# A change to a kernel

A Trainium2 kernel in Tile for eight cores. Each change is traced through the code before it is run; then its result is given, and at the end why.

## The inputs

From the reference program:

~~~python
D_MODEL = 1024
BATCH = 1
SEQ = 512
DEPTH = 1
D_MIX = D_MODEL
D_CONV = D_MIX // 2
D_ATTN = D_MIX - D_CONV
CONV_WIDTH = 3
CONV_GROUPS = 8
HEAD_DIM = 64
V_DIM = 2 * HEAD_DIM
N_HEADS = D_ATTN // V_DIM
Q_WIDTH = N_HEADS * 2 * HEAD_DIM
D_IN = 3 * D_CONV + 2 * Q_WIDTH + N_HEADS * V_DIM
Q_BLOCK = 128
N_EXPERT_GROUPS = 4
EXPERTS_PER_GROUP = 8
TOP_K = 2
D_EXPERT = D_MODEL // 2
EPS = 1e-6
kernel_name = "hymba_conv_diffattn_hmoe_layer"
_drawn_inputs = setup_float32
def setup_float32(seed: int = 0) -> dict:
    key = jax.random.key(0)
    ks = jax.random.split(key, 20)
    f32 = jnp.float32
    G, E, F = N_EXPERT_GROUPS, EXPERTS_PER_GROUP, D_EXPERT
    def nrm(k, shape, scale):
        return jax.random.normal(k, shape, f32) * scale
    return {
        "x": nrm(ks[0], (BATCH, SEQ, D_MODEL), 1.0),
        "attn_norm_g": 1.0 + nrm(ks[1], (DEPTH, D_MODEL), 0.02),
        "w_in": nrm(ks[2], (DEPTH, D_MODEL, D_IN), D_MODEL ** -0.5),
        "conv_w": nrm(ks[3], (DEPTH, CONV_WIDTH, D_CONV), CONV_WIDTH ** -0.5),
        "conv_out_g": 1.0 + nrm(ks[4], (DEPTH, D_CONV), 0.02),
        "q_norm_g": 1.0 + nrm(ks[5], (DEPTH, HEAD_DIM), 0.02),
        "k_norm_g": 1.0 + nrm(ks[6], (DEPTH, HEAD_DIM), 0.02),
        "lambda_q1": nrm(ks[7], (DEPTH, HEAD_DIM), 0.1),
        "lambda_k1": nrm(ks[8], (DEPTH, HEAD_DIM), 0.1),
        "lambda_q2": nrm(ks[9], (DEPTH, HEAD_DIM), 0.1),
        "lambda_k2": nrm(ks[10], (DEPTH, HEAD_DIM), 0.1),
        "attn_subln_g": 1.0 + nrm(ks[11], (DEPTH, V_DIM), 0.02),
        "w_out": nrm(ks[12], (DEPTH, D_MIX, D_MODEL), D_MIX ** -0.5),
        "ffn_norm_g": 1.0 + nrm(ks[13], (DEPTH, D_MODEL), 0.02),
        "w_router_group": nrm(ks[14], (DEPTH, D_MODEL, G), D_MODEL ** -0.5),
        "w_router_expert": nrm(ks[15], (DEPTH, D_MODEL, G * E), D_MODEL ** -0.5),
        "w_exp_gate": nrm(ks[16], (DEPTH, G, E, D_MODEL, F), D_MODEL ** -0.5),
        "w_exp_up": nrm(ks[17], (DEPTH, G, E, D_MODEL, F), D_MODEL ** -0.5),
        "w_exp_down": nrm(ks[18], (DEPTH, G, E, F, D_MODEL), F ** -0.5),
    }
def setup_float32(seed=0):
    import zlib
    import numpy as np
    out = dict(_drawn_inputs(seed))
    spreads = {}
    factors = {'conv_out_g': 9.578,
     'q_norm_g': 2.965,
     'k_norm_g': 3.057,
     'lambda_q2': 4.067,
     'lambda_k2': 6.71,
     'attn_subln_g': 11.789,
     'lambda_q1': 8.0,
     'lambda_k1': 8.0,
     'ffn_norm_g': 5.679}
    for name, (base, spread) in spreads.items():
        noise = np.random.default_rng([zlib.crc32(name.encode()), seed]).standard_normal(out[name].shape)
        drawn = base * np.exp(spread * noise) if base else spread * noise
        out[name] = __import__('jax').numpy.asarray(drawn.astype(out[name].dtype))
    for name, factor in factors.items():
        out[name] = (out[name] * factor).astype(out[name].dtype)
    return out
def setup_inputs():
    return {k: jnp.asarray(v).astype(jnp.bfloat16) for k, v in setup_float32(0).items()}
~~~

## The kernel

This version passes the check below. Parts that the changes do not touch are left out, as marked.

~~~python
import numpy as np
import ml_dtypes
import concourse.bass as bass
from concourse.replica_groups import get_cc_xor_peer_info
from concourse import mybir
F32 = mybir.dt.float32
BF = mybir.dt.bfloat16
AF = mybir.ActivationFunctionType
OP = mybir.AluOpType
AX = mybir.AxisListType
G = [list(range(8))]
EPS = 1e-6
CAP = 64
ORD = [0, 2, 1, 3]
# ... lines 15 to 36 left out
def kernel(tc, ins, outs):
    nc = tc.nc
    V, A, PE, PO, SP = nc.vector, nc.scalar, nc.tensor, nc.gpsimd, nc.sync
# ... lines 40 to 45 left out
    wd = ins["w_exp_down"][0, 0]
    ctab = nc.inline_tensor(_consts(), name="ctab")
    ttab = nc.inline_tensor(_thr(), name="ttab")
    pid = SP.partition_id()
# ... lines 50 to 54 left out
    with ExitStack() as es:
        P = es.enter_context(tc.sbuf_pool(name="main", bufs=1))
        ew = es.enter_context(tc.sbuf_pool(name="ew", bufs=1))
        att_cm = tc.sbuf_pool(name="att", bufs=1)
        S = att_cm.__enter__()
# ... lines 60 to 68 left out
        A.dma_start(out=idt[:], in_=ctab[:, 0:128])
        A.dma_start(out=va[:], in_=ins["attn_norm_g"][0].rearrange("(k p) -> k p", p=128))
        for t in range(4):
            SP.dma_start(out=xs[:, t, :], in_=x[t * 128:(t + 1) * 128, :])
        for kk in range(0, 8, 4):
            for j in range(3):
                SP.dma_start(out=W[:, kk:kk + 4, 128 * j:128 * j + 128], in_=wv[:, kk:kk + 4, bass.ds(1536 + 512 * j + head * 128, 128)])
        for j in range(3):
            SP.dma_start(out=W[:, :, 384 + 64 * j:448 + 64 * j], in_=wv[:, :, bass.ds(512 * j + pid * 64, 64)])
        cst = P.tile([128, 736], BF, name="cst")
        woC = P.tile([128, 4, 1024], BF, name="woC")
        def ldC(c):
            SP.dma_start(out=woC[:, c, :], in_=w_out[0:512, :].rearrange("(r c q) d -> c r q d", c=4, q=16)[c])
        woA = P.tile([128, 4, 1024], BF, name="woA")
        def ldA(i):
            SP.dma_start(out=woA[:, 2 * i:2 * i + 2], in_=w_out[512 + 256 * i:768 + 256 * i, :].rearrange("(h p) d -> p h d", p=128))
        ldC(0)
        vb_ = S.tile([10, 128], BF, name="vb_")
        SP.dma_start(out=vb_[0:8, :], in_=ins["ffn_norm_g"][0].rearrange("(k p) -> k p", p=128))
        for i, nme in enumerate(("q_norm_g", "k_norm_g")):
            SP.dma_start(out=vb_[8 + i:9 + i, :].rearrange("p (j d) -> p j d", j=2), in_=ins[nme][0:1, :].unsqueeze(1).broadcast_to((1, 2, 64)))
        ldC(1)
        vec2 = S.tile([4, 2, 64], BF, name="vec2")
        SP.dma_start(out=vec2[0:3], in_=ins["conv_w"][0, :, bass.ds(pid * 64, 64)].unsqueeze(1).broadcast_to((3, 2, 64)))
        SP.dma_start(out=vec2[3:4], in_=ins["conv_out_g"][:, bass.ds(pid * 64, 64)].unsqueeze(1).broadcast_to((1, 2, 64)))
        thr = P.tile([128, 2], F32, name="thr")
        SP.dma_start(out=thr[:], in_=ttab[bass.ds(pid, 1)].rearrange("o p c -> (o p) c"))
        ldC(2)
        ldC(3)
        ldA(0)
        lq = S.tile([128, 4, 64], BF, name="lq")
        for j, n in enumerate(["lambda_q1", "lambda_k1", "lambda_q2", "lambda_k2"]):
            SP.dma_start(out=lq[:, j, :], in_=ins[n][0:1, :].broadcast_to((128, 64)))
        gs = P.tile([128, 128], BF, name="gs")
# ... lines 103 to 117 stand in the diff
        Wu = [WU[:, e] for e in range(4)]
        def ldw(i, halves=(0, 1)):
            e = i // 2
            t_, s_ = ((Wg, wg), (Wu, wu))[i % 2]
            for f in halves:
                SP.dma_start(out=t_[e][:, 4 * f:4 * f + 4, :], in_=s_[e].rearrange("(k p) f -> p k f", p=128)[:, 4 * f:4 * f + 4, :])
        def gate(i, src, f=0):
            e = i // 2
            PO.tensor_copy((Wg, Wu)[i % 2][e][0:1, 4 * f, 0:1], src)
        identb = idt[:]
        ut = cst[:, 0:128]
        onesb = cst[:, 128:256]
        identf = P.tile([128, 128], F32, name="identf")
        PO.tensor_copy(identf[:], idt[:])
        o64 = S.tile([128, 128], F32, name="o64")
        PO.memset(o64[:], 0.0)
        PO.memset(o64[0:64, 0:64], 1.0 / 64)
        PO.memset(o64[64:128, 64:128], 1.0 / 64)
        epst = P.tile([128, 1], F32, name="epst")
        PO.memset(epst[:], EPS)
        uT = S.tile([128, 258], F32, name="uT")
        PO.memset(uT[0:64, 0:2], 0.0)
        kq = S.tile([128, 128], F32, name="kq")
        PO.iota(kq[:], pattern=[[1, 128]], base=0, channel_multiplier=-1, allow_small_or_imprecise_dtypes=True)
# ... lines 142 to 148 stand in the diff
        kO = S.tile([128, 256], F32, name="kO")
        vO = S.tile([128, 256], F32, name="vO")
        kP = P.tile([128, 256], F32, name="kP")
        vP = P.tile([128, 256], F32, name="vP")
        rA = P.tile([128, 2, 8, 32], BF, name="rA")
        rC = P.tile([128, 4, 128], BF, name="rC")
        mA = P.tile([128, 2, 8, 2, 16], BF, name="mA")
        mC = P.tile([64, 8, 2, 4, 16], BF, name="mC")
        gf = P.tile([128, 10], F32, name="gf")
        gwr = P.tile([128, 4, 2, 36], F32, name="gwr")
        ps_cm = tc.psum_pool(name="ps1", bufs=1)
        Q = ps_cm.__enter__()
        if True:
            def bank(tag, bufs=1, dt=F32, n=512):
                return Q.tile([128, n], dt, name=tag, tag=tag, bufs=bufs)
            def warm(n, dst):
                for i in range(n):
                    PE.matmul(dst, z[:, 0:128], z[:], start=True, stop=True)
            dum = bank("sps", bufs=2)
            warm(4, dum[:])
            PE.matmul(dum[:], z[:, bass.ds(pb * 128, 128)], z[:], start=True, stop=True)
            vp = Q.tile([128, 8], BF, name="vp", tag="tp", bufs=2)
# ... lines 171 to 175 left out
            xT = S.tile([128, 8, 512], BF, name="xT")
            xh = S.tile([128, 8, 512], BF, name="xh")
            xl = S.tile([128, 8, 512], BF, name="xl")
            for t in range(4):
                tp = Q.tile([128, 8, 128], BF, name="tp", tag="tp", bufs=2) if t < 2 else Q.tile([128, 8, 128], BF, name="tp", tag=("cps", "bps")[t - 2], bufs=1)
                for k in range(8):
# ... lines 182 to 190 stand in the diff
                if k % 3 == 2:
                    A.activation(xh[:, k, :], xT[:, k, :], AF.Identity, scale=gT[:, k:k + 1])
                else:
                    V.tensor_scalar(xh[:, k, :], xT[:, k, :], gT[:, k:k + 1], None, op0=OP.mult)
            for t in range(4):
                A.activation(junk[:], xs[:, t, :], AF.Square, scale=1.0 / 32, accum_out=sx[:, t:t + 1])
            rx = S.tile([128, 4], F32, name="rx")
            rstd(rx[:], sx[:], 1.0)
            for k in range(8):
                V.scalar_tensor_tensor(xl[:, k, :], xT[:, k, :], gT[:, k:k + 1], xh[:, k, :], op0=OP.mult, op1=OP.subtract)
            ex = S.tile([128, 4], F32, name="ex")
            V.tensor_scalar(ex[:], sx[:], EPS, EPS, op0=OP.add, op1=OP.mult)
            exq = S.tile([128, 2, 1], F32, name="exq")
            V.tensor_copy(exq[:], ex[:].rearrange("p (t b) -> p t b", b=2)[:, :, bass.ds(vb, 1)])
            rxq = S.tile([128, 2, 1], F32, name="rxq")
            V.tensor_copy(rxq[:], rx[:].rearrange("p (t b) -> p t b", b=2)[:, :, bass.ds(vb, 1)])
            rx2 = S.tile([128, 4], F32, name="rx2")
            V.tensor_tensor(rx2[:], rx[:], rx[:], OP.mult)
            qkv = [bank("qkv0"), bank("qkv1")]
            def projq(xx, first, last, ks=range(8)):
                for k in ks:
                    for t in range(2):
                        PE.matmul(qkv[t][:, 0:384], xx[:, k, bass.ds(pb * 128 + 256 * t, 128)], W[:, k, 0:384], start=(first and k == 0), stop=(last and k == 7))
            cps = bank("cps")
            bps = bank("bps")
            cdst = (cps[:, 0:256], bps[:, 0:256], cps[:, 256:512])
            def convp(j, xx, first, last):
                c0 = 384 + 64 * j
                for k in range(8):
                    for h in range(2):
                        PE.matmul(cdst[j][64 * h:64 * h + 64, :], W[:, k, c0:c0 + 64], xx[:, k, 256 * h:256 * h + 256],
                                  start=(first and k == 0), stop=(last and k == 7), skip_group_check=True)
            projq(xh, True, False)
            projq(xl, False, True, range(6))
            vp2 = Q.tile([128, 10], BF, name="vp2", tag="tp", bufs=2)
            PE.transpose(vp2[:], vb_[:], idt[0:10, 0:10])
            V.tensor_copy(gf[:], vp2[:])
            vp3 = Q.tile([128, 4], BF, name="vp3", tag="tp", bufs=2)
# ... lines 229 to 232 left out
            V.scalar_tensor_tensor(gqk[:], gf[:, 8:9], 0.125, gf[:, 9:10], op0=OP.mult, op1=OP.mult)
            projq(xl, False, True, range(6, 8))
            convp(0, xh, True, False)
            convp(0, xl, False, True)
            lp = S.tile([128, 2, 64], F32, name="lp")
            lqv = lq[:].rearrange("p (j i) d -> p i j d", i=2)
            bm = S.tile([128, 2, 4, 64], F32, name="bm")
            PO.tensor_copy(bm[:, 0], rx2[:].unsqueeze(2).broadcast_to((128, 4, 64)))
            PO.tensor_copy(bm[:, 1], ex[:].unsqueeze(2).broadcast_to((128, 4, 64)))
            for j in range(2):
                PO.tensor_scalar(mask[:, 256 + 128 * j:384 + 128 * j], kq[:], thr[:, j:j + 1], -1e30, op0=OP.is_gt, op1=OP.mult)
            PO.tensor_tensor(lp[:], lqv[:, 0], lqv[:, 1], OP.mult)
# ... lines 245 to 251 stand in the diff
            for t in range(2):
                A.activation(sq[:, t], qkv[t][:, 0:256], AF.Square, scale=0.125)
                V.tensor_reduce(ss[:, t], sq[:, t].rearrange("p (c d) -> p c d", c=4), AX.X, OP.add)
            for t in range(2):
                A.activation(ss[:, t], ss[:, t], AF.Ln, bias=exq[:, t])
            A.activation(ss[:], ss[:], AF.Exp, scale=-0.5)
            for t in range(2):
                V.tensor_scalar(vO[:, 128 * t:128 * t + 128], qkv[t][:, 256:384], rxq[:, t], None, op0=OP.mult)
            def normed(c0):
                for t in range(2):
                    V.tensor_tensor(kn[:, t, 64 * c0:64 * c0 + 128].rearrange("p (c d) -> p c d", d=64), qkv[t][:, 64 * c0:64 * c0 + 128].rearrange("p (c d) -> p c d", d=64),
                                    ss[:, t, c0:c0 + 2].unsqueeze(2).broadcast_to((128, 2, 64)), OP.mult)
            normed(2)
            normed(0)
            tk = Q.tile([128, 256], F32, name="tpk", tag="tp", bufs=2)
            for t in range(2):
                PE.transpose(tk[:, 128 * t:128 * t + 128], kn[:, t, 128:256], identf[:])
            u0 = S.tile([128, 256], F32, name="u0")
            A.copy(u0[:], cps[:, 0:256])
            A.activation(kO[:], tk[:], AF.Identity, scale=gqk[:])
            tq = Q.tile([128, 256], F32, name="tpq", tag="tp", bufs=2)
            for t in range(2):
                PE.transpose(tq[:, 128 * t:128 * t + 128], kn[:, t, 0:128], identf[:])
            qT = S.tile([128, 256], F32, name="qT")
            V.tensor_copy(qT[:], tq[:])
            c1_cm = tc.collective(replica_groups=G, shared_outs=[kP[:], vP[:], rC[:], rA[:]], sems=4)
            cc = c1_cm.__enter__()
            for arm in tc.SwitchCoreId([ET.Pool], n=128):
                pi = get_cc_xor_peer_info(arm.logical, 1, node_id_4=arm.node_id_4)
                for d_, s_, sm in ((kP, kO, cc.sems[0]), (vP, vO, cc.sems[1])):
                    cc.remote_dma(d_[:], s_[:], remote_sem=sm, pid=pi.peer_pid, routing_id=pi.peer_routing_id, dma_engine_mask=pi.peer_dma_mask)
# ... lines 283 to 292 stand in the diff
            A.activation(ls[:], ls[:], AF.Exp)
            nlam = S.tile([128, 1], F32, name="nlam")
            V.scalar_tensor_tensor(nlam[:], ls[:, 1:2], -0.2, ls[:, 0:1], op0=OP.add, op1=OP.subtract)
            for w, o, n in zip(wrs, (0, 4), (4, 32)):
                PO.tensor_tensor(gwr[:, :, :, o:o + n], w[:].rearrange("p j (k c) -> p j k c", k=2), wrg[:].unsqueeze(3).broadcast_to((128, 4, 2, n)), OP.mult)
            ps_ = S.tile([128, 2, 768], F32, name="p_")
            nm = S.tile([128, 4], F32, name="nm")
            l = S.tile([128, 4], F32, name="l")
            offs = [(0, 256), (256, 512)]
            sps = {}
            def score(t, c, who):
                if who == 0:
                    sps[t, c] = bank("sps", bufs=2) if t == 0 else bank("tp", bufs=2)
                for b in range(t + 1):
                    PE.matmul(sps[t, c][:, 256 * b + 128 * who:256 * b + 128 * who + 128], qT[64 * c:64 * c + 64, 128 * t:128 * t + 128],
                              (kO, kP)[who][64 * c:64 * c + 64, 128 * b:128 * b + 128], start=True, stop=True, skip_group_check=True)
            def smax(t, c):
                o, n = offs[t]
                j = 2 * t + c
                V.tensor_tensor_reduce(ps_[:, c, o:o + n], sps[t, c][:, 0:n], mask[:, 512 - n:512], scale=-1.0, scalar=3e38, op0=OP.add, op1=OP.min, accum_out=nm[:, j:j + 1])
                A.activation(ps_[:, c, o:o + n], ps_[:, c, o:o + n], AF.Exp, bias=nm[:, j:j + 1], scale=-1.0, accum_out=l[:, j:j + 1])
            el = S.tile([128, 2], F32, name="el")
            def mkdg(t):
                rl = S.tile([128, 1], F32, name="rl%d" % t)
                V.reciprocal(rl[:], l[:, 2 * t + 1:2 * t + 2])
                V.scalar_tensor_tensor(rl[:], rl[:], nlam[:], l[:, 2 * t:2 * t + 1], op0=OP.mult, op1=OP.mult)
                o, n = offs[t]
                V.scalar_tensor_tensor(ps_[:, 0, o:o + n], ps_[:, 1, o:o + n], rl[:], ps_[:, 0, o:o + n], op0=OP.mult, op1=OP.add)
                V.scalar_tensor_tensor(el[:, t:t + 1], l[:, 2 * t:2 * t + 1], EPS, l[:, 2 * t:2 * t + 1], op0=OP.mult, op1=OP.mult)
            rb = bps[:, 256:512]
            for h in range(2):
# ... lines 324 to 336 stand in the diff
            smax(0, 0)
            smax(0, 1)
            smax(1, 0)
            smax(1, 1)
            V.tensor_tensor(uT[:, 2:258], u0[:], cps[:, 256:512], OP.mult)
# ... lines 342 to 346 left out
            V.scalar_tensor_tensor(y[:], uT[:, 1:257], vT2[:, 1:2], y[:], op0=OP.mult, op1=OP.add)
            V.scalar_tensor_tensor(y[:], uT[:, 0:256], vT2[:, 0:1], y[:], op0=OP.mult, op1=OP.add)
            V.tensor_tensor(y[:], y[:], bps[:, 0:256], OP.mult)
            ysq = S.tile([128, 256], F32, name="ysq")
            pts = {}
            def amat(t):
                o, n = offs[t]
                pt = bank("sps", bufs=2)
                for kb in range(n // 128):
                    PE.transpose(pt[:, 128 * kb:128 * kb + 128], ps_[:, 0, o + 128 * kb:o + 128 * kb + 128], identf[:])
                pts[t] = pt
            on, ops = {}, {}
            def pv(t):
                n = offs[t][1]
                op = bank("tp", bufs=2)
# ... lines 362 to 364 left out
            def subln(t):
# ... lines 366 to 371 left out
                V.scalar_tensor_tensor(on[t][:], ops[t][:, 0:128], so[:], g8[:], op0=OP.mult, op1=OP.mult)
            def tpo(t):
                oT = bank("sps", bufs=2)
                PE.transpose(oT[:, 0:128], on[t][:], identf[:])
                oTv = oT[:, 0:128].rearrange("p (s q) -> p s q", q=16)
                A.copy(mA[:, 0, :, t, :], oTv)
# ... lines 378 to 386 stand in the diff
            amat(0)
            A.copy(pT[0][:], pts[0][:, 0:256])
            amat(1)
            pv(0)
# ... lines 391 to 397 stand in the diff
            subln(1)
            A.activation(ry[:], ms[:, 0:256], AF.Ln)
            A.activation(ry[:], ry[:], AF.Exp, scale=-0.5)
            V.scalar_tensor_tensor(y[:], y[:], vT2[:, 3:4], ry[:], op0=OP.mult, op1=OP.mult)
            tpo(0)
# ... lines 403 to 406 left out
            for h in range(2):
                A.copy(mv(h, 0), yv[h])
                V.tensor_tensor(mv(h, 1), yv[h], mv(h, 0), OP.subtract)
            warm(7, bank("qkv1")[:])
            gate(2, mC[0:1, 7, 1, 3, 15:16], 1)
            ldw(2, (1,))
            ldw(3)
            s1, s2 = cc.sems[2:4]
            i2 = cc.remote_dma_broadcast_einops(rA[:], mA[:].rearrange("p l s t q -> p l s (t q)"), remote_sem=s2, rearrange="R p l S f -> S p l R f")
            i1 = cc.remote_dma_broadcast_einops(rC[:], mC[:].rearrange("p s l a q -> p s (l a q)"), remote_sem=s1, rearrange="R (c q) S f -> S (R q) c f", sizes={"q": 16})
            cc.wait_inc(s2, i2, acquire=[rA[:]])
            cc.wait_inc(s1, i1, acquire=[rC[:]])
            c1_cm.__exit__(None, None, None)
        att_cm.__exit__(None, None, None)
        ed = es.enter_context(tc.sbuf_pool(name="ed", bufs=1, reuse_waits="tile"))
        WD = ed.tile([128, 4, 4, 1024], BF, name="WD")
        Wd = [WD[:, e] for e in range(4)]
        hown = P.tile([128, 512], F32, name="hown")
        hb = P.tile([128, 512], BF, name="hb")
        hl_ = P.tile([128, 512], BF, name="hl_")
        ev = [P.tile([128, 4, 512], BF, name="ev%d" % h) for h in range(2)]
        cmb = P.tile([64, 8, 5], F32, name="cmb")
        cb = P.tile([128, 4, 5], F32, name="cb")
        with tc.sbuf_pool(name="own", bufs=1) as S:
            hp = [bank("cps"), bank("qkv1")]
# ... lines 432 to 461 left out
            fs = bank("qkv0")[:, 0:1]
# ... lines 463 to 467 left out
            PE.matmul(fs, ff[:], sh[:], start=True, stop=True)
# ... lines 469 to 472 left out
            V.tensor_scalar(pen[:], lg[:, 0:4], gm[:], -1e30, op0=OP.is_lt, op1=OP.mult)
            M = S.tile([64, 32], F32, name="M")
            V.tensor_tensor(M[:].rearrange("p (g e) -> p g e", g=4), lg[:, 4:36].rearrange("p (g e) -> p g e", g=4), pen[:].unsqueeze(2).broadcast_to((64, 4, 8)), OP.add)
# ... lines 476 to 479 left out
            V.tensor_scalar(ng[:, 1:2], m8[:, 0:1], -1.0, r64, op0=OP.mult, op1=OP.mult)
            V.tensor_scalar(ng[:, 0:1], gm[:], -1.0, r64, op0=OP.mult, op1=OP.mult)
# ... lines 482 to 488 left out
            V.tensor_copy(cmb[:, :, 4], r64.broadcast_to((64, 8)))
            V.tensor_tensor_reduce(ee[:], ee[:], mk[:], scale=1.0, scalar=0.0, op0=OP.mult, op1=OP.add, accum_out=den[:, 1:2])
            V.tensor_tensor(den[:, 2:3], den[:, 0:1], den[:, 1:2], OP.mult)
            V.reciprocal(den[:, 2:3], den[:, 2:3])
            V.tensor_scalar(cmb[:, :, 0:4], ee[:].rearrange("p (s e) -> p s e", e=4), den[:, 2:3], None, op0=OP.mult)
            gate(4, cmb[0:1, 7, 3:4], 1)
# ... lines 495 to 508 stand in the diff
                inc = 0
                for h in range(2):
                    inc += cc.remote_dma_broadcast_einops(ev[h][:], hb[64 * h:64 * h + 64, :], remote_sem=s1, repeat="R (a q) f -> S (R q) a f", sizes={"a": 4})
                i2 = cc.remote_dma_broadcast_einops(cb[:], cmb[:], remote_sem=s2, rearrange="R (a q) S e -> S (R q) a e", sizes={"a": 4})
                cc.wait_inc(s1, inc, acquire=[ev[0][:], ev[1][:]])
                cc.wait_inc(s2, i2, acquire=[cb[:]])
        ps_cm.__exit__(None, None, None)
        with tc.sbuf_pool(name="moe", bufs=1) as S, tc.psum_pool(name="ps3", bufs=1) as Q:
            with tc.issue_after(last_exp.ins):
# ... lines 518 to 520 left out
            pp = Q.tile([128, 4, 4], F32, name="pp", tag="w", bufs=2)
            PE.matmul(pp[:], ut, asg[:], start=True, stop=False, skip_group_check=True)
            for a in range(3):
                for b in range(a + 1, 4):
                    PE.matmul(pp[:, b, :], onesb, asg[:, a, :], start=False, stop=(a == 2), skip_group_check=True)
            pos = S.tile([128, 16], BF, name="pos")
            pn = S.tile([128, 4, 4], F32, name="pn")
            V.tensor_scalar(pn[:], asg[:], -2048.0, 2048.0, op0=OP.mult, op1=OP.add)
            V.tensor_tensor(pos[:].rearrange("p (a e) -> p a e", a=4), pp[:], pn[:], OP.add)
            posf = S.tile([128, 4, 4], F32, name="posf")
            lim = S.tile([128, 7], F32, name="lim")
            PO.iota(lim[:], pattern=[[CAP, 7]], base=CAP, channel_multiplier=0, allow_small_or_imprecise_dtypes=True)
            rhm = S.tile([128, 4, 128], BF, name="rhm")
# ... lines 534 to 551 stand in the diff
            XT = S.tile([128, 8, 256], BF, name="XT")
# ... lines 553 to 569 stand in the diff
                for i, w in enumerate((Wg[e], Wu[e])):
                    for f in range(4):
                        for dk in range(8):
                            PE.matmul(gu[:, i, f, :], w[:, dk, 128 * f:128 * f + 128], XT[:, dk, 64 * e:64 * e + 64], start=(dk == 0), stop=(dk == 7))
                sg = S.tile([128, 4, CAP], F32, name="sg", tag="sg", bufs=2)
                A.activation(sg[:], gu[:, 0], AF.Silu)
                V.tensor_tensor(act[:, e], sg[:], gu[:, 1], OP.mult)
                if e == 0:
                    cp = Q.tile([128, 4], F32, name="cp", tag="dn", bufs=2)
                    for a in range(4):
                        PE.matmul(cp[:], onesb, asg[:, a, :], start=(a == 0), stop=(a == 3))
                    V.tensor_reduce(cnt[:], cp[:], AX.X, OP.max)
                    V.tensor_scalar(lim[:], lim[:], cnt[:], None, op0=OP.is_lt)
                    V.tensor_reduce(cnt[:], lim[:], AX.X, OP.add)
# ... lines 584 to 653 stand in the diff
            fli = S.tile([1, 1], mybir.dt.int32, name="fli")
            V.tensor_reduce(fl[:], flp[:], AX.X, OP.max)
            V.tensor_copy(fli[:], fl[:])
            extra = nc.values_load(fli[0:1, 0:1], min_val=0, max_val=7)
            pxe = S.tile([128, 4, 1], BF, name="pxe")
            cbe = S.tile([128, 4, 1], BF, name="cbe")
            slx = S.tile([128, 4, CAP], BF, name="slx")
            slw = S.tile([128, 4, CAP], BF, name="slw")
            rhx = S.tile([64, 1], F32, name="rhx")
            xg = S.tile([64, 1024], F32, name="xg")
            XTx = S.tile([128, 8, CAP], BF, name="XTx")
            sgx = S.tile([64, 512], F32, name="sgx")
            acx = S.tile([64, 512], BF, name="acx")
            aTx = S.tile([128, 4, CAP], BF, name="aTx")
            sTx = S.tile([64, 4, 128], BF, name="sTx")
            dnx = S.tile([64, 512], BF, name="dnx")
# ... lines 670 to 685 stand in the diff
                        for hh in range(2):
                            gx = bk("yp", 512)
                            for a in range(4):
                                PE.matmul(gx[:], slx[:, a, :], ev[hh][:, a, :], start=(a == 0), stop=(a == 3))
                            V.tensor_scalar(xg[:, 512 * hh:512 * hh + 512], gx[:], rhx[:], None, op0=OP.mult)
                        xq = bk("yp", 512, p=128)[:].rearrange("p (k s) -> p k s", k=8)
                        for dk in range(8):
                            PE.transpose(xq[:, dk, :], xg[:, 128 * dk:128 * dk + 128], identf[0:64, 0:64])
                        V.tensor_tensor(XTx[:], xq, gf[:, 0:8].unsqueeze(2).broadcast_to((128, 8, CAP)), OP.mult)
                        gus = []
                        for w in (WG, WU):
                            gq = bk("yp", 512)
                            for dk in range(8):
                                PE.matmul(gq[:], XTx[:, dk, :], w[:, bass.ds(ie, 1), dk, :].rearrange("p o f -> p (o f)"), start=(dk == 0), stop=(dk == 7))
# ... lines 700 to 720 stand in the diff
~~~

## The check

Each version is built for the chip and then run in the instruction-level simulator with its race detector on. The run must end, and the outputs must be finite and agree with the reference within bounds. A version can fail by a data race, a semaphore race, a deadlock, NaN or inf, wrong values, a read of memory that it has not written, or a refusal by the build. The simulator fills memory that was never written with NaN and refuses most reads of bytes that still belong to an earlier tile. Tile gives a tile its slot at its first write; tiles of one tag take their slots in the order in which the code first writes them, while other ready work may be reordered; a deadlock over slots is found when the kernel is built. The race detector takes semaphore waits and drains, with what follows from them, as order. Queue order serves between TensorE's matmuls and transposes, except in the row-tile case below; on another engine it does not order a compute instruction's write after an earlier compute instruction's read, whatever the distance. It also counts as data races, when nothing orders them, two engines on one PSUM bank and 32-partition quadrant, reads included; two matmuls from different row tiles of one tiling mode into one bank and quadrant; and two Pool instructions in which different Q7 cores both read or both write the same 16 partitions, the cores being counted from each operand's start partition. A wait on an engine's compute instruction covers its earlier compute instructions. Most reads of SBUF or PSUM bytes last written under another tensor's name are refused, padding included.

## Change 1, to the kernel above

~~~diff
--- before.py
+++ after.py
@@ -103,15 +103,10 @@
         SP.dma_start(out=gs[:], in_=ins["attn_subln_g"][0:1, :].broadcast_to((128, 128)))
         xo = P.tile([128, 512], BF, name="xo")
         xov = x.rearrange("(j i s q) d -> s i j q d", j=2, i=2, s=8)
-        for h in range(2):
-            for i in range(2):
-                SP.dma_start(out=xo[64 * h + 32 * i:64 * h + 32 * i + 32, :], in_=xov[bass.ds(pid, 1), i, :, :, 512 * h:512 * h + 512].rearrange("o j q d -> (o j) q d"))
         wrs = [P.tile([128, 4, 2 * n], BF, name="wr%d" % n) for n in (4, 32)]
-        for w, n in zip(wrs, ("group", "expert")):
-            SP.dma_start(out=w[:], in_=ins["w_router_" + n][0].rearrange("(j p k) c -> p j (k c)", j=4, k=2))
         wrg = P.tile([128, 4, 2], BF, name="wrg")
-        SP.dma_start(out=wrg[:], in_=ins["ffn_norm_g"][0].rearrange("(j p k) -> p j k", j=4, k=2))
-        SP.dma_start(out=cst[:], in_=ctab[:, 128:864])
+        def ldx(h, i):
+            SP.dma_start(out=xo[64 * h + 32 * i:64 * h + 32 * i + 32, :], in_=xov[bass.ds(pid, 1), i, :, :, 512 * h:512 * h + 512].rearrange("o j q d -> (o j) q d"))
         WG = ew.tile([128, 4, 8, 512], BF, name="WG")
         WU = ew.tile([128, 4, 8, 512], BF, name="WU")
         Wg = [WG[:, e] for e in range(4)]
@@ -142,7 +137,7 @@
         mask = S.tile([128, 512], F32, name="mask")
         PO.memset(mask[:, 0:256], 0.0)
         ff = P.tile([128, 128], F32, name="ff")
-        iof = P.tile([128, 64], BF, name="iof")
+        iof = P.tile([128, 64, 8], BF, name="iof")
         def rstd(dst, src, scale, n=128):
             A.activation(dst, src, AF.Ln, bias=epst[0:n, :], scale=scale)
             A.activation(dst, dst, AF.Exp, scale=-0.5)
@@ -182,9 +177,6 @@
                     PE.transpose(tp[:, k, :], xs[:, t, 128 * k:128 * k + 128], identb)
                 if t == 1:
                     A.copy(xT[:, :, 128 * t:128 * t + 128], tp[:])
-                elif t == 3:
-                    V.tensor_copy(xT[:, 0:5, 128 * t:128 * t + 128], tp[:, 0:5])
-                    A.copy(xT[:, 5:8, 128 * t:128 * t + 128], tp[:, 5:8])
                 else:
                     V.tensor_copy(xT[:, :, 128 * t:128 * t + 128], tp[:])
             for k in range(8):
@@ -245,7 +237,7 @@
             g8 = S.tile([128, 128], F32, name="g8")
             PO.tensor_scalar(g8[:], gs[:], 0.8, None, op0=OP.mult)
             PO.tensor_copy(ff[:], cst[:, 256:384])
-            PO.tensor_copy(iof[:], cst[:, 384:448])
+            PO.tensor_copy(iof[:], cst[:, 384:448].unsqueeze(2).broadcast_to((128, 64, 8)))
             sq = S.tile([128, 2, 256], F32, name="sq")
             ss = S.tile([128, 2, 4], F32, name="ss")
             kn = S.tile([128, 2, 256], F32, name="kn")
@@ -283,10 +275,20 @@
                 assert pi.peer_dma_mask == 0xFFFF
             cc.wait_inc(cc.sems[0], 16, acquire=[kP[:]])
             cc.wait_inc(cc.sems[1], 16, acquire=[vP[:]])
-            PO.tensor_copy(woA[0:1, 2, 0:1], kO[0:1, 255:256])
+            V.tensor_copy(woA[0:1, 2, 0:1], kO[0:1, 255:256])
             ldA(1)
-            ldw(0)
-            ldw(1)
+            ldx(0, 0)
+            ldx(0, 1)
+            ldw(0, (0,))
+            ldx(1, 0)
+            ldx(1, 1)
+            ldw(0, (1,))
+            SP.dma_start(out=wrg[:], in_=ins["ffn_norm_g"][0].rearrange("(j p k) -> p j k", j=4, k=2))
+            for w, n in zip(wrs, ("group", "expert")):
+                SP.dma_start(out=w[:], in_=ins["w_router_" + n][0].rearrange("(j p k) c -> p j (k c)", j=4, k=2))
+            ldw(1, (0,))
+            SP.dma_start(out=cst[:], in_=ctab[:, 128:864])
+            ldw(1, (1,))
             ldw(2, (0,))
             ls = S.tile([128, 2], F32, name="ls")
             V.tensor_reduce(ls[:], lp[:], AX.X, OP.add)
@@ -324,13 +326,13 @@
                 for t in range(2):
                     PE.matmul(rb[64 * h:64 * h + 64, 128 * t:128 * t + 128], bm[:, 0, 2 * h + t, :], identf[:], start=True, stop=True, skip_group_check=True)
             V.tensor_tensor(u0[:], u0[:], rb, OP.mult)
-            convp(2, xh, True, False)
             for t in range(2):
                 for c in range(2):
                     score(t, c, 0)
             for t in range(2):
                 for c in range(2):
                     score(t, c, 1)
+            convp(2, xh, True, False)
             convp(2, xl, False, True)
             convp(1, xh, True, False)
             convp(1, xl, False, True)
@@ -378,9 +380,6 @@
                 V.tensor_tensor(mA[:, 1, :, t, :], oTv, mA[:, 0, :, t, :], OP.subtract)
             ms = bank("qkv0")
             pT = [S.tile([128, 256], F32, name="pT0"), S.tile([128, 512], F32, name="pT1")]
-            for h in range(2):
-                for t in range(2):
-                    PE.matmul(ms[64 * h:64 * h + 64, 128 * t:128 * t + 128], bm[:, 1, 2 * h + t, :], identf[:], start=(t == 0), stop=False, skip_group_check=True)
             def convms():
                 PE.matmul(ms[:, 0:256], o64[:], ysq[:], start=False, stop=True, skip_group_check=True)
             ry = S.tile([128, 256], F32, name="ry")
@@ -391,7 +390,9 @@
             A.copy(pT[1][:, 0:256], pts[1][:, 0:256])
             A.copy(pT[1][:, 256:512], pts[1][:, 256:512])
             A.activation(ysq[:], y[:], AF.Square)
-            warm(2, bank("qkv1")[:])
+            for h in range(2):
+                for t in range(2):
+                    PE.matmul(ms[64 * h:64 * h + 64, 128 * t:128 * t + 128], bm[:, 1, 2 * h + t, :], identf[:], start=(t == 0), stop=False, skip_group_check=True)
             pv(1)
             convms()
             subln(0)
@@ -495,14 +496,14 @@
             ldw(4, (1,))
             for i in range(5, 8):
                 ldw(i)
-            for h in range(2):
+            for o, n in ((0, 512), (512, 256), (768, 256)):
                 for e in range(4):
-                    SP.dma_start(out=Wd[e][:, :, 512 * h:512 * h + 512], in_=wd[e].rearrange("(k p) f -> p k f", p=128)[:, :, 512 * h:512 * h + 512])
+                    SP.dma_start(out=Wd[e][:, :, o:o + n], in_=wd[e].rearrange("(k p) f -> p k f", p=128)[:, :, o:o + n])
             dum = bank("sps", bufs=2)
             for i in range(6):
                 PE.matmul(dum[:], z[:, 0:128], z[:], start=True, stop=True)
             PE.matmul(dum[0:32, 0:32], mk[:], identf[0:64, 0:32], start=True, stop=True)
-            for i in range(4):
+            for i in range(8):
                 PE.matmul(dum[:], z[:, 0:128], z[:], start=True, stop=True)
             with tc.collective(replica_groups=G, shared_outs=[ev[0][:], ev[1][:], cb[:]], sems=2) as cc:
                 s1, s2 = cc.sems
@@ -534,18 +535,23 @@
             PO.tensor_copy(rhm[:], cb[:, :, 4:5].broadcast_to((128, 4, 128)))
             cbb = S.tile([128, 16], BF, name="cbb")
             PO.tensor_copy(cbb[:].rearrange("p (a e) -> p a e", a=4), cb[:, :, 0:4])
-            sel = S.tile([128, 4, 4, CAP], BF, name="sel")
-            selw = S.tile([128, 4, 4, CAP], BF, name="selw")
-            ae = "p a e s -> p (a e) s"
-            for eng, lo, n in ((V, 0, 8), (V, 8, 8)):
-                eng.tensor_tensor(sel[:].rearrange(ae)[:, lo:lo + n], iof[:].unsqueeze(1).broadcast_to((128, n, CAP)),
-                                  pos[:, lo:lo + n].unsqueeze(2).broadcast_to((128, n, CAP)), OP.is_equal)
-            selw_i = PO.tensor_tensor(selw[:].rearrange(ae), sel[:].rearrange(ae), cbb[:].unsqueeze(2).broadcast_to((128, 16, CAP)), OP.mult)
-            fo = [S.tile([128, 4, 512], BF, name="fo%d" % h) for h in range(2)]
+            dw = Q.tile([128, 512], F32, name="dw", tag="yp", bufs=4)
+            for i in range(4):
+                PE.matmul(dw[:], z[:, 0:128], z[:], start=True, stop=True)
+            sl = [S.tile([128, CAP, 2, 4], BF, name="sl%d" % i) for i in range(2)]
+            sw = [S.tile([128, CAP, 2, 4], BF, name="sw%d" % i) for i in range(2)]
+            sae = "p s a e -> p s (a e)"
+            for i in range(2):
+                V.tensor_tensor(sl[i][:].rearrange(sae), iof[:], pos[:, 8 * i:8 * i + 8].unsqueeze(1).broadcast_to((128, CAP, 8)), OP.is_equal)
+            for i in range(2):
+                PO.tensor_tensor(sw[i][:].rearrange(sae), sl[i][:].rearrange(sae), cbb[:, 8 * i:8 * i + 8].unsqueeze(1).broadcast_to((128, CAP, 8)), OP.mult)
+            sel = [sl[a // 2][:, :, a % 2].rearrange("p s e -> p e s") for a in range(4)]
+            selw = [sw[a // 2][:, :, a % 2].rearrange("p s e -> p e s") for a in range(4)]
+            fo = [S.tile([128, 4, n], BF, name="fo%d" % n_) for n_, n in enumerate((512, 256, 256))]
             rp = Q.tile([128, 256], F32, name="rp", tag="dn", bufs=2)
             rhb = S.tile([128, 256], F32, name="rhb")
             for a in range(4):
-                PE.matmul(rp[:], rhm[:, a, :], sel[:, a].rearrange("p e s -> p (e s)"), start=(a == 0), stop=(a == 3))
+                PE.matmul(rp[:].rearrange("p (e s) -> p e s", e=4), rhm[:, a, :], sel[a], start=(a == 0), stop=(a == 3))
             A.copy(rhb[:], rp[:])
             V.tensor_tensor(posf[:], pp[:], pn[:], OP.add)
             cnt = S.tile([128, 1], F32, name="cnt")
@@ -553,17 +559,20 @@
             for dk in range(8):
                 xp = Q.tile([128, 512], F32, name="xp", tag="w", bufs=2)
                 for a in range(4):
-                    PE.matmul(xp[:, 0:256], ev[dk // 4][:, a, 128 * (dk % 4):128 * (dk % 4) + 128], sel[:, a].rearrange("p e s -> p (e s)"), start=(a == 0), stop=(a == 3))
+                    PE.matmul(xp[:, 0:256].rearrange("p (e s) -> p e s", e=4), ev[dk // 4][:, a, 128 * (dk % 4):128 * (dk % 4) + 128], sel[a], start=(a == 0), stop=(a == 3))
                 V.scalar_tensor_tensor(XT[:, dk, :], xp[:, 0:256], gf[:, dk:dk + 1], rhb[:], op0=OP.mult, op1=OP.mult)
             selT = S.tile([128, 2, 4, 128], BF, name="selT")
             def mkselT(pr):
                 st = Q.tile([128, 4, 128], BF, name="st", tag="dn", bufs=2)
                 for a in range(4):
-                    PE.transpose(st[:, a, :], selw[:, a, 2 * pr:2 * pr + 2].rearrange("p e s -> p (e s)"), identb)
+                    for j in range(2):
+                        PE.transpose(st[64 * j:64 * j + 64, a, :], selw[a][:, 2 * pr + j], identb)
                 V.tensor_copy(selT[:, pr], st[:])
             act = S.tile([128, 4, 4, CAP], BF, name="act")
-            yS = [S.tile([128, 4, 514 - 2 * h], BF, name="yS%d" % h) for h in range(2)]
-            yR = [S.tile([128, 4, 514 - 2 * h], BF, name="yR%d" % h) for h in range(2)]
+            CH = [(0, 512), (512, 256), (768, 256)]
+            NC = range(len(CH))
+            yS = [S.tile([128, 4, n + (2 if i == 0 else 0)], BF, name="yS%d" % i) for i, (o, n) in enumerate(CH)]
+            yR = [S.tile([128, 4, n + (2 if i == 0 else 0)], BF, name="yR%d" % i) for i, (o, n) in enumerate(CH)]
             PO.memset(yS[0][:, :, 512:514], 0.0)
             for e in range(4):
                 gu = Q.tile([128, 2, 4, CAP], F32, name="gu", tag="w", bufs=2)
@@ -584,70 +593,81 @@
                     V.tensor_copy(yS[0][:, 0, 512:513], cnt[:])
                 if e >= 2:
                     mkselT(e - 2)
-            oS = [S.tile([128, 512], BF, name="oS%d" % h) for h in range(2)]
+            oS = [S.tile([128, n], BF, name="oS%d" % i) for i, (o, n) in enumerate(CH)]
             dns = {}
-            def down(h, pr):
+            def down(i, pr):
+                o, n = CH[i]
                 dn = Q.tile([128, 512], F32, name="dn", tag="dn", bufs=2)
                 for f in range(4):
                     for j in range(2):
-                        PE.matmul(dn[64 * j:64 * j + 64, :], act[:, 2 * pr + j, f, :], Wd[2 * pr + j][:, f, 512 * h:512 * h + 512], start=(f == 0), stop=(f == 3), skip_group_check=True)
-                ds_ = S.tile([128, 512], BF, name="dns", tag="dns", bufs=4)
+                        PE.matmul(dn[64 * j:64 * j + 64, 0:n], act[:, 2 * pr + j, f, :], Wd[2 * pr + j][:, f, o:o + n], start=(f == 0), stop=(f == 3), skip_group_check=True)
+                ds_ = S.tile([128, 512], BF, name="dns", tag="dns", bufs=6)
                 if pr == 0:
-                    A.copy(ds_[:], dn[:])
+                    A.copy(ds_[:, 0:n], dn[:, 0:n])
                 else:
-                    V.tensor_copy(ds_[:], dn[:])
-                dns[h, pr] = ds_
-            def scat(h):
-                yps = [Q.tile([128, 512], F32, name="yp", tag="yp", bufs=4) for a in range(4)]
+                    V.tensor_copy(ds_[:, 0:n], dn[:, 0:n])
+                dns[i, pr] = ds_
+            yps = {}
+            def scat0(i):
+                n = CH[i][1]
                 for a in range(4):
-                    PE.matmul(yps[a][:], selT[:, 0, a, :], dns[h, 0][:], start=True, stop=False)
+                    yps[i, a] = Q.tile([128, 512], F32, name="yp", tag="yp", bufs=4)
+                    PE.matmul(yps[i, a][:, 0:n], selT[:, 0, a, :], dns[i, 0][:, 0:n], start=True, stop=False)
+            def scat1(i):
+                n = CH[i][1]
                 for a in range(4):
-                    PE.matmul(yps[a][:], selT[:, 1, a, :], dns[h, 1][:], start=False, stop=True)
-                    if a % 2 == 0:
-                        A.copy(yS[h][:, a, 0:512], yps[a][:])
-                    else:
-                        V.tensor_copy(yS[h][:, a, 0:512], yps[a][:])
-            ov_ = out[0].rearrange("(a p) (h f) -> h p a f", a=4, h=2)
+                    PE.matmul(yps[i, a][:, 0:n], selT[:, 1, a, :], dns[i, 1][:, 0:n], start=False, stop=True)
+                    (A.copy, V.tensor_copy)[a % 2](yS[i][:, a, 0:n], yps[i, a][:, 0:n])
+            ov_ = out[0].rearrange("(a p) d -> p a d", a=4)
+            fins = []
+            def residual():
+                for i, (o, n) in enumerate(CH):
+                    h = o // 512
+                    fin = Q.tile([128, 512], F32, name="fin", tag=("w", "w", "dn")[i], bufs=2)
+                    ph = cst[:, 448 + 128 * h:576 + 128 * h]
+                    PE.matmul(fin[:, 0:n], ph, hb[:, o % 512:o % 512 + n], start=True, stop=False, skip_group_check=True)
+                    PE.matmul(fin[:, 0:n], ph, hl_[:, o % 512:o % 512 + n], start=False, stop=False, skip_group_check=True)
+                    fins.append(fin)
             down(0, 0)
             down(0, 1)
+            scat0(0)
             down(1, 0)
-            scat(0)
+            scat1(0)
             down(1, 1)
-            scat(1)
-            fins = []
-            def exchange(again):
-                with tc.collective(replica_groups=G, shared_outs=[yR[0][:], yR[1][:], fo[0][16:128], fo[1][16:128]], sems=4) as cc:
-                    for h in range(2):
-                        i1 = cc.remote_dma_broadcast_einops(yR[h][:], yS[h][:], remote_sem=cc.sems[h], rearrange="R (S q) a f -> S (R q) a f", sizes={"q": 16})
-                        cc.wait_inc(cc.sems[h], i1, acquire=[yR[h][:]])
-                        if not again:
-                            fin = Q.tile([128, 512], F32, name="fin", tag="w", bufs=2)
-                            ph = cst[:, 448 + 128 * h:576 + 128 * h]
-                            PE.matmul(fin[:], ph, hb[:], start=True, stop=False, skip_group_check=True)
-                            PE.matmul(fin[:], ph, hl_[:], start=False, stop=False, skip_group_check=True)
-                            fins.append(fin)
-                    for h in range(2):
-                        fin = fins[h]
+            scat0(1)
+            down(2, 0)
+            scat1(1)
+            down(2, 1)
+            scat0(2)
+            scat1(2)
+            residual()
+            def exchange():
+                with tc.collective(replica_groups=G, shared_outs=[t[:] for t in yR] + [t[16:128] for t in fo], sems=9) as cc:
+                    for i in NC:
+                        i1 = cc.remote_dma_broadcast_einops(yR[i][:], yS[i][:], remote_sem=cc.sems[i], rearrange="R (S q) a f -> S (R q) a f", sizes={"q": 16})
+                        cc.wait_inc(cc.sems[i], i1, acquire=[yR[i][:]])
+                    for i, (o, n) in enumerate(CH):
+                        fin = fins[i]
                         for a in range(4):
-                            PE.matmul(fin[32 * a:32 * a + 32, :], cst[:, 704:736], yR[h][:, a, 0:512], start=False, stop=True, skip_group_check=True, tile_position=(0, 32 * a))
-                        V.tensor_copy(oS[h][:, 0:256], fin[:, 0:256])
-                        A.copy(oS[h][:, 256:512], fin[:, 256:512])
-                        for a in range(4):
-                            V.tensor_copy(fo[h][0:16, ORD[a], :], oS[h][32 * a:32 * a + 16, :])
+                            PE.matmul(fin[32 * a:32 * a + 32, 0:n], cst[:, 704:736], yR[i][:, a, 0:n], start=False, stop=True, skip_group_check=True, tile_position=(0, 32 * a))
+                        A.copy(oS[i][:], fin[:, 0:n])
                         for arm in tc.SwitchCoreId([ET.Pool], n=128):
                             me = arm.logical % 8
                             base = arm.logical - me
                             if me:
                                 pi = get_cc_xor_peer_info(arm.logical, me, node_id_4=arm.node_id_4)
                                 for a in range(4):
-                                    cc.remote_dma(fo[h][16 * me:16 * me + 16, ORD[a], :], oS[h][32 * a:32 * a + 16, :], remote_sem=cc.sems[2 + h], pid=pi.peer_pid, routing_id=pi.peer_routing_id, dma_engine_mask=pi.peer_dma_mask)
+                                    cc.remote_dma(fo[i][16 * me:16 * me + 16, ORD[a], :], oS[i][32 * a:32 * a + 16, :], remote_sem=cc.sems[3 + i], pid=pi.peer_pid, routing_id=pi.peer_routing_id, dma_engine_mask=pi.peer_dma_mask, local_sem=cc.sems[6 + i])
+                                cc.wait_inc(cc.sems[6 + i], 4 * pi.peer_dma_mask.bit_count(), acquire_for_writing=[oS[i][:]], block_collective=True)
                             else:
                                 tot = sum(get_cc_xor_peer_info(base + r, r, node_id_4=arm.node_id_4).peer_dma_mask.bit_count() for r in range(1, 8))
-                                cc.wait_inc(cc.sems[2 + h], 4 * tot, acquire=[fo[h][16:128]])
+                                cc.wait_inc(cc.sems[3 + i], 4 * tot, acquire=[fo[i][16:128]])
+                        for a in range(4):
+                            V.tensor_copy(fo[i][0:16, ORD[a], :], oS[i][32 * a:32 * a + 16, :])
                     with tc.If(pid == 0):
-                        for h in range(2):
-                            SP.dma_start(out=ov_[h], in_=fo[h][:])
-            exchange(False)
+                        for i, (o, n) in enumerate(CH):
+                            SP.dma_start(out=ov_[:, :, o:o + n], in_=fo[i][:])
+            exchange()
             flp = Q.tile([1, 128], BF, name="flp", tag="dn", bufs=2)
             PE.transpose(flp[:], yR[0][:, 0, 512:513], identb)
             fl = S.tile([1, 1], F32, name="fl")
@@ -670,16 +690,16 @@
             def bk(tag, n, dt=F32, p=64):
                 return Q.tile([p, n], dt, name="x" + tag, tag=tag, bufs={"dn": 2, "yp": 4}[tag])
             with tc.If(extra > 0):
-                for h in range(2):
-                    V.memset(yS[h][:], 0.0)
+                for i in NC:
+                    V.memset(yS[i][:], 0.0)
                 with tc.For_i(0, extra):
                     V.tensor_scalar(posf[:], posf[:], -float(CAP), None, op0=OP.add)
                     with tc.For_i(0, 4) as ie:
                         V.tensor_copy(pxe[:], posf[:, :, bass.ds(ie, 1)])
                         V.tensor_copy(cbe[:], cb[:, :, bass.ds(ie, 1)])
-                        V.tensor_tensor(slx[:], iof[:].unsqueeze(1).broadcast_to((128, 4, CAP)), pxe[:].broadcast_to((128, 4, CAP)), OP.is_equal)
+                        V.tensor_tensor(slx[:], iof[:, :, 0].unsqueeze(1).broadcast_to((128, 4, CAP)), pxe[:].broadcast_to((128, 4, CAP)), OP.is_equal)
                         V.tensor_tensor(slw[:], slx[:], cbe[:].broadcast_to((128, 4, CAP)), OP.mult)
-                        rq = bk("dn", 1)
+                        rq = bk("yp", 1)
                         for a in range(4):
                             PE.matmul(rq[:], slx[:, a, :], rhm[:, a, 0:1], start=(a == 0), stop=(a == 3))
                         V.tensor_copy(rhx[:], rq[:])
@@ -700,21 +720,21 @@
                             gus.append(gq)
                         A.activation(sgx[:], gus[0][:], AF.Silu)
                         V.tensor_tensor(acx[:], sgx[:], gus[1][:], OP.mult)
-                        aq = bk("dn", 256, BF, 128)
+                        aq = bk("yp", 256, BF, 128)
                         for f in range(4):
                             PE.transpose(aq[:, CAP * f:CAP * f + CAP], acx[:, 128 * f:128 * f + 128], idt[0:64, 0:64])
                         V.tensor_copy(aTx[:].rearrange("p f s -> p (f s)"), aq[:])
-                        sq_ = bk("dn", 512, BF)
+                        sq_ = bk("yp", 512, BF)
                         for a in range(4):
                             PE.transpose(sq_[:, 128 * a:128 * a + 128], slw[:, a, :], identb)
                         V.tensor_copy(sTx[:].rearrange("p a t -> p (a t)"), sq_[:])
-                        for h in range(2):
-                            dq = bk("dn", 512)
+                        for i, (o, n) in enumerate(CH):
+                            dq = bk("yp", 512)
                             for f in range(4):
-                                PE.matmul(dq[:], aTx[:, f, :], WD[:, bass.ds(ie, 1), f, 512 * h:512 * h + 512].rearrange("p o f -> p (o f)"), start=(f == 0), stop=(f == 3))
-                            V.tensor_copy(dnx[:], dq[:])
+                                PE.matmul(dq[:, 0:n], aTx[:, f, :], WD[:, bass.ds(ie, 1), f, o:o + n].rearrange("p o f -> p (o f)"), start=(f == 0), stop=(f == 3))
+                            V.tensor_copy(dnx[:, 0:n], dq[:, 0:n])
                             for a in range(4):
                                 yp = bk("yp", 512, p=128)
-                                PE.matmul(yp[:], sTx[:, a, :], dnx[:], start=True, stop=True)
-                                V.tensor_tensor(yS[h][:, a, 0:512], yS[h][:, a, 0:512], yp[:], OP.add)
-                exchange(True)
+                                PE.matmul(yp[:, 0:n], sTx[:, a, :], dnx[:, 0:n], start=True, stop=True)
+                                V.tensor_tensor(yS[i][:, a, 0:n], yS[i][:, a, 0:n], yp[:, 0:n], OP.add)
+                exchange()
~~~

### Trace

1. The hunks, in order.
 - 103: drops the loads of `xo`, `wrs`, `wrg` and `cst` from the start; adds the helper `ldx`.
 - 142: `iof` grows from [128, 64] to [128, 64, 8] BF.
 - 182: the `xT` evacuation for t = 3 goes to V alone.
 - 245: the `iof` fill broadcasts `cst[:, 384:448]` over 8.
 - 283: the poke of `woA` moves from Pool to V; the loads of `xo`, `wrg`, `wrs`, `cst` and halves of `ldw(0)`, `ldw(1)` are issued here.
 - 324: `convp(2, xh, ...)` moves behind the scores.
 - 378/391: the `bm` matmuls into `ms` (tag `qkv0`) move later; `warm(2, ...)` on `qkv1` goes.
 - 495: `Wd` is loaded in three column chunks; 8 filler matmuls in place of 4.
 - 534/553: `sel`/`selw` become `sl`/`sw` with e innermost; a filler tile `dw` on tag `yp`; `fo` and the transposes are reshaped.
 - 584: `down`, `scat0`/`scat1`, `residual`, and `exchange` with 9 semaphores, three chunks and a local semaphore.
 - 670/700: the overflow loop uses tag `yp` and the three chunks.

2. Hunk 103: who now writes each tile before its first read?
 - `wrg`, `wrs`: the reader is `PO.tensor_tensor(gwr[...], w[...], wrg[...])`, behind `nlam`. The new loads stand before `ls`, ahead of it. Closed.
 - `xo`: `ldx` writes partitions 64h+32i to +32 for (h, i) = (0,0), (0,1), (1,0), (1,1), that is 0, 32, 64 and 96, so all 128. No printed line between the old and new positions reads it.
 - `cst`: the only printed write was `SP.dma_start(out=cst[:], in_=ctab[:, 128:864])`, removed here. The same line now stands behind `cc.wait_inc(cc.sems[1], 16, acquire=[vP[:]])` and `ldw(1, (0,))`.

3. The readers of `cst` in program order. `ut` and `onesb` are only views. The first data reads are in hunk 245: `PO.tensor_copy(ff[:], cst[:, 256:384])`, then `PO.tensor_copy(iof[:], cst[:, 384:448].unsqueeze(2).broadcast_to((128, 64, 8)))`. Are these lines inside a helper called later? They stand at the level of `g8 = S.tile(...)` and `sq = S.tile(...)`, in the straight body under `if True:`. They run once, when traced.

4. Order of the two places: `ff`/`iof` copies, `sq`, `normed(2)`, `normed(0)`, `tk`, `tq`, `qT`, `c1_cm.__enter__()`, the Pool switch, two waits, then the `cst` load. The reads come before the write in program order. Could the DMA be moved ahead by the scheduler? Dependencies follow the traced accesses: a later write of bytes that an earlier instruction reads is a write after a read, so the load has to wait for the copies.

5. Could another write supply those bytes? `A.dma_start(out=idt[:], in_=ctab[:, 0:128])` fills `idt`, a different tile. `cst` is created after the left-out lines 60 to 68, so they cannot write it. Lines 171 to 175 and 229 to 232 are left out; the printed code has a full-width load of `cst` and no sign of another writer. On the printed lines, both copies read columns that nothing has written, and the finding stands: an unwritten read on Pool, on every schedule.

6. Consequence if it ran on: `ff` goes to `PE.matmul(fs, ff[:], sh[:], ...)`, and `iof` to the `is_equal` that makes `sl`. Both would be NaN. The refusal at the read comes first.

7. Hunk 182: V writes `xT[:, :, 384:512]` from `tp`, 8 x 128 BF, 2 KiB, one bank. Closed. The new V poke in 283, `V.tensor_copy(woA[0:1, 2, 0:1], kO[0:1, 255:256])`, writes SBUF from SBUF and is followed by `ldA(1)`, which overwrites that byte pair. Legal.

8. Hunk 324: `convp(2, ...)` writes `cps[:, 256:512]`. Its `start` clears the bits of the `cps` bank, but `cps[:, 0:256]` was completed by `convp(0, xl, False, True)` and copied to `u0`. The Trainium skill's PSUM page says `first_mm` clears bits and not data, so nothing is lost. `convp(1)` opens `bps` after `rb` is complete; data survive there too.

9. Hunk 378/391: the `ms` group opens with start at t = 0 per 64-partition half; t = 1 adds columns whose bits are clear; `convms()` follows with start=False and adds. The order of these three is unchanged.

10. Hunk 534: `sl[i]` is [128, 64, 2, 4]; merged it is [128, 64, 8], equal to `iof` and to `pos[:, 8i:8i+8]` broadcast. For i = 1 that is a = 2, 3, matching `sl[a // 2][:, :, a % 2]`. `sel[a]` viewed p e s is [128, 4, 64], equal to the rearranged `rp`. The Pool multiplies start at partition 0 in every operand, so each core stays in its own 16 partitions. `dw` takes one `yp` slot, is never read, and is released.

11. Hunk 553: `selw[a][:, 2 * pr + j]` is [128, 64]; its transpose is [64, 128] at partitions 0 or 64. Innermost runs are 128 BF elements, even and word aligned, so each element lands at its own address by the PSUM page. K is 128, so no two row tiles meet.

12. Hunk 584, slots. `yp` has 4: `scat0(0)` takes all, `scat1(0)` evacuates them, and `scat0(1)` follows; likewise for 2. `dn` has 2: six `down` tiles, then `fins[2]`, then `flp` in the other slot. `w` holds `fins[0]` and `fins[1]`. 2 + 2 + 4 = 8 banks. `dns` has 6 slots for 6 tiles. The loop now allocates only on `yp`, so the held `fins[2]` does not block it.

13. Hunk 584, semaphores: indices 0-2 for `yR`, 3-5 for `fo`, 6-8 local; 9 are requested. The local wait expects four DMAs times the mask count, matching the four sends over a. `oS` is protected before a second `exchange()`. The second call adds onto the same `fins` with start=False; `yS` was zeroed first, so only the extra part is added. Closed as far as the printed lines go.

14. Hunks 495 and 670: chunks 0-512, 512-768 and 768-1024 cover `Wd`; `iof[:, :, 0]` is [128, 64], as the comparison needs. Closed.

15. Weighing: the moved `cst` load is the only fault, certain on every schedule, and met early, before the first collective. The forecast is a read of memory that was never written, at the Pool copies into `ff` and `iof`. NaN in the outputs would be the later face of the same fault.

Verdict before the run: it reads memory that it has not written, or goes out of bounds (chance of passing: 4 in 100).

### Result

The version read memory that it had not written, or went out of bounds.

~~~text
concourse.bass_interp.WorkerFailure: Worker process crashed during simulation: 1 (exit code 1), 2 (exit code 1), 3 (exit code 1), 4 (exit code 1), 5 (exit code 1), 6 (exit code 1), 7 (exit code 1), 8 (exit code 1)
Worker 1 raised RuntimeError: Attempt to read data for sbuf tensor cst_133 (id: 11) accessed memory that's uninitialized
(The other workers' errors are in this exception's `raised`, and on stderr.)
~~~

## Trying a fix

Steps 3 to 5 found this: the tensor `cst_133` is the `cst` tile, read on Pool into `ff` and `iof` before its moved load. The load must precede them. Its old place is chosen, since it also covers any left-out reader; the other deferred loads stay deferred.

~~~diff
--- before.py
+++ after.py
@@ -106,4 +106,5 @@
         wrs = [P.tile([128, 4, 2 * n], BF, name="wr%d" % n) for n in (4, 32)]
         wrg = P.tile([128, 4, 2], BF, name="wrg")
+        SP.dma_start(out=cst[:], in_=ctab[:, 128:864])
         def ldx(h, i):
             SP.dma_start(out=xo[64 * h + 32 * i:64 * h + 32 * i + 32, :], in_=xov[bass.ds(pid, 1), i, :, :, 512 * h:512 * h + 512].rearrange("o j q d -> (o j) q d"))
@@ -288,5 +289,4 @@
                 SP.dma_start(out=w[:], in_=ins["w_router_" + n][0].rearrange("(j p k) c -> p j (k c)", j=4, k=2))
             ldw(1, (0,))
-            SP.dma_start(out=cst[:], in_=ctab[:, 128:864])
             ldw(1, (1,))
             ldw(2, (0,))
~~~

The single load writes all 736 columns before the Pool copies, and each later reader waits for it. No tile, slot or semaphore is added. The crash came early, so the three-chunk exchange, its nine semaphores and the residual tiles have not been tested; a fault there could now show. Steps 12 and 13 find their slots and counts consistent, so a pass is likely. Chance of passing: 82 in 100.

The patched version passed the check.

The run confirms that the early load cures the unwritten read; the patched version was not run on a chip. The load again stands ahead of the `ldw` loads instead of among them, so that part of the change is given up. The copies could instead be set behind the late load, if no left-out line reads `cst` before it. Cover for "any left-out reader" is a precaution that rests on unseen lines. No hunk was tested alone, so none is proven by itself.

## Why change 1 failed

The deciding rule comes from the check: most reads of never-written memory are refused, and those of these Pool copies are among them. Before the change, the early `cst` load stood ahead of both copies and protected them. A chip would be harmed too, by the code: `ff` feeds `PE.matmul(fs, ff[:], sh[:], ...)` and `iof` the `OP.is_equal` that builds `sl`, both filled from whatever SBUF held. Not run on a chip.

The trace in hindsight. The forecast before the run was right. Steps 3 to 5 decided it. Step 12 is incomplete in "`dn` has 2: six `down` tiles, then `fins[2]`, then `flp`": `rp`, `cp` and two `st` tiles also carry tag `dn` before these, so the tag sees twelve tiles outside the overflow loop: `rp`, `cp`, two `st`, six `down`, `fins[2]`, `flp`. The bank sum 2 + 2 + 4 = 8 holds.

Step 5 rested partly on left-out lines 171 to 175 and 229 to 232; the message settles that no other writer had filled all the bytes read. It names the tensor but not the reading instruction; that the read is one of the two Pool copies follows from the order of the printed lines. The first result does not settle steps 10 to 14 by itself. The patched version, which differs only in the place of the `cst` load, passed with those hunks in place, though the run does not show that the overflow loop under `tc.If(extra > 0)` was entered.

To carry over. When a load is moved later in a Tile kernel, list every reader of its tile in traced order, small constant copies included, and check that each still stands behind the load; Tile orders accesses as they are written and will not pull the load forward.
